# Keeping the split high and low weight halves in DRAM after the first block and reloading them in later blocks, with new raw-buffer, ring and semaphore accounting

A Trainium2 kernel in raw Bass, reviewed for correctness before it was run.

## The reference

~~~python
import jax, jax.numpy as jnp
from jax import lax
import numpy as np
D_MODEL = 1024
BATCH = 1
SEQ = 4096
DEPTH = 1
CHUNK = 64
GLA_WIDTH = D_MODEL // 2
GLA_HEADS = 4
GLA_DV = GLA_WIDTH // GLA_HEADS
GLA_DK = GLA_DV // 2
GLA_KW = GLA_HEADS * GLA_DK
GLA_LOWRANK = 16
GLA_GATE_NORM = 16.0
HG_WIDTH = D_MODEL // 2
HG_EXPAND = 128
HG_HEADS = HG_WIDTH // HG_EXPAND
HG_DK = HG_EXPAND
HG_DV = HG_WIDTH // HG_HEADS
IN_WIDTHS = [GLA_KW, GLA_KW, GLA_WIDTH, GLA_WIDTH, GLA_LOWRANK,
             HG_WIDTH, HG_WIDTH, HG_WIDTH, HG_WIDTH, 2 * D_MODEL]
IN_TOTAL = int(sum(IN_WIDTHS))
IN_SPLITS = [int(s) for s in np.cumsum(IN_WIDTHS)[:-1]]
EPS = 1e-6
LB_FLOOR = 1e-30
kernel_name = "hybrid_gla_hgrn2_chunk_causal_adaln"
def rms_norm(x, w):
    xf = x.astype(jnp.float32)
    y = xf * lax.rsqrt(jnp.mean(xf * xf, axis=-1, keepdims=True) + EPS)
    return (y * w.astype(jnp.float32)).astype(x.dtype)
def chunk_gated_state(q, k, v, log_decay):
    B, S, H, dk = q.shape
    dv = v.shape[-1]
    N = S // CHUNK
    qc = q.reshape(B, N, CHUNK, H, dk)
    kc = k.reshape(B, N, CHUNK, H, dk).astype(jnp.float32)
    vc = v.reshape(B, N, CHUNK, H, dv).astype(jnp.float32)
    G = jnp.cumsum(log_decay.reshape(B, N, CHUNK, H, dk).astype(jnp.float32), axis=2)
    G_end = G[:, :, -1]
    k_dec = kc * jnp.exp(G_end[:, :, None] - G)
    dS = jnp.einsum('bnlhk,bnlhv->nbhkv', k_dec, vc)
    A = jnp.exp(jnp.transpose(G_end, (1, 0, 2, 3)))
    def step(S_prev, inp):
        a, d = inp
        S_new = a[..., None] * S_prev + d
        return S_new, S_new
    S0 = jnp.zeros((B, H, dk, dv), jnp.float32)
    _, S_all = lax.scan(step, S0, (A, dS))
    o = jnp.einsum('bnlhk,nbhkv->bnlhv', qc.astype(jnp.float32), S_all)
    return o.reshape(B, S, H, dv).astype(v.dtype)
def setup_inputs(seed: int = 0) -> dict:
    key = jax.random.key(seed)
    ks = jax.random.split(key, 16)
    D = D_MODEL
    nrm = jax.random.normal
    f32 = jnp.float32
    return {
        "x": nrm(ks[0], (BATCH, SEQ, D), f32),
        "c": nrm(ks[1], (BATCH, D), f32),
        "norm_w": 1.0 + 0.02 * nrm(ks[2], (DEPTH, D), f32),
        "ada_w": nrm(ks[3], (DEPTH, D, 3 * D), f32) * D ** -0.5,
        "ada_b": 0.02 * nrm(ks[4], (DEPTH, 3 * D), f32),
        "w_in": nrm(ks[5], (DEPTH, D, IN_TOTAL), f32) * D ** -0.5,
        "gla_wa2": nrm(ks[6], (DEPTH, GLA_LOWRANK, GLA_KW), f32) * GLA_LOWRANK ** -0.5,
        "gla_ba": 0.1 * nrm(ks[7], (DEPTH, GLA_KW), f32),
        "gla_norm_w": 1.0 + 0.02 * nrm(ks[8], (DEPTH, GLA_DV), f32),
        "hgrn_gamma": nrm(ks[9], (DEPTH, HG_WIDTH), f32),
        "hgrn_norm_w": 1.0 + 0.02 * nrm(ks[10], (DEPTH, HG_DV), f32),
        "merge_b": 0.02 * nrm(ks[11], (DEPTH, 2 * D), f32),
        "w_up_gla": nrm(ks[12], (DEPTH, GLA_WIDTH, D), f32) * GLA_WIDTH ** -0.5,
        "w_up_hgrn": nrm(ks[13], (DEPTH, HG_WIDTH, D), f32) * HG_WIDTH ** -0.5,
        "w_out": nrm(ks[14], (DEPTH, D, D), f32) * D ** -0.5,
        "final_norm_w": 1.0 + 0.02 * nrm(ks[15], (D,), f32),
    }
def reference(x, c, norm_w, ada_w, ada_b, w_in, gla_wa2, gla_ba, gla_norm_w, hgrn_gamma,
              hgrn_norm_w, merge_b, w_up_gla, w_up_hgrn, w_out, final_norm_w):
    B, S, _ = x.shape
    sm = jax.nn.softmax(hgrn_gamma.astype(jnp.float32), axis=0)
    lower_bounds = jnp.cumsum(sm, axis=0) - sm[0]
    c_act = jax.nn.silu(c)
    for l in range(DEPTH):
        mod = c_act @ ada_w[l] + ada_b[l]
        shift, scale, gate = jnp.split(mod, 3, axis=-1)
        h = rms_norm(x, norm_w[l]) * (1.0 + scale[:, None]) + shift[:, None]
        p = h @ w_in[l]
        gq, gk, gv, gz, glr, hq, hf, hi, hz, mg = jnp.split(p, IN_SPLITS, axis=-1)
        log_a = jax.nn.log_sigmoid((glr @ gla_wa2[l] + gla_ba[l]).astype(jnp.float32)) / GLA_GATE_NORM
        o_g = chunk_gated_state(
            (gq * GLA_DK ** -0.5).reshape(B, S, GLA_HEADS, GLA_DK),
            gk.reshape(B, S, GLA_HEADS, GLA_DK),
            gv.reshape(B, S, GLA_HEADS, GLA_DV),
            log_a.reshape(B, S, GLA_HEADS, GLA_DK))
        o_g = rms_norm(o_g, gla_norm_w[l]) * jax.nn.silu(gz.reshape(B, S, GLA_HEADS, GLA_DV))
        o_g = o_g.reshape(B, S, GLA_WIDTH)
        lb = jnp.clip(lower_bounds[l], 0.0, 1.0 - 1e-6)
        zf = hf.astype(jnp.float32)
        log_f = jnp.logaddexp(jnp.log(jnp.maximum(lb, LB_FLOOR)),
                              jnp.log1p(-lb) + jax.nn.log_sigmoid(zf))
        k_h = ((1.0 - lb) * jax.nn.sigmoid(-zf)).astype(x.dtype)
        o_h = chunk_gated_state(
            (jax.nn.silu(hq) * HG_DK ** -0.5).reshape(B, S, HG_HEADS, HG_DK),
            k_h.reshape(B, S, HG_HEADS, HG_DK),
            hi.reshape(B, S, HG_HEADS, HG_DV),
            log_f.reshape(B, S, HG_HEADS, HG_DK))
        o_h = rms_norm(o_h, hgrn_norm_w[l]) * jax.nn.silu(hz.reshape(B, S, HG_HEADS, HG_DV))
        o_h = o_h.reshape(B, S, HG_WIDTH)
        g_a, g_b = jnp.split(jax.nn.sigmoid(mg + merge_b[l]), 2, axis=-1)
        m = g_a * (o_g @ w_up_gla[l]) + g_b * (o_h @ w_up_hgrn[l])
        x = x + gate[:, None] * (m @ w_out[l])
    return rms_norm(x, final_norm_w)
_drawn_inputs = setup_inputs
def setup_inputs(seed=0):
    import zlib
    import numpy as np
    out = dict(_drawn_inputs(seed))
    spreads = {}
    factors = {'norm_w': 4.44,
     'gla_ba': 2.875,
     'gla_norm_w': 8.0,
     'hgrn_norm_w': 8.0,
     'merge_b': 8.0,
     'final_norm_w': 2.846}
    for name, (base, spread) in spreads.items():
        noise = np.random.default_rng([zlib.crc32(name.encode()), seed]).standard_normal(out[name].shape)
        drawn = base * np.exp(spread * noise) if base else spread * noise
        out[name] = __import__('jax').numpy.asarray(drawn.astype(out[name].dtype))
    for name, factor in factors.items():
        out[name] = (out[name] * factor).astype(out[name].dtype)
    return out
~~~

## The kernel before

This version passed the check below.

Parts that the change does not touch are left out, as marked.

~~~python
import concourse.bass as bass
from concourse import mybir
from contextlib import ExitStack
P = 128
D = 1024
KT = D // P
T = 512
NT = T // P
CHUNK = 64
NC_BLK = T // CHUNK
LR = 16
GKW = 256
GW = GKW + LR
HEADS = 4
EPS = 1e-6
RAW, RING = 4, 3
SLOT_W = 4 * GW
F0, GK0, I0, GV0, GQ0, HQ0, GZ0, HZ0, MG0 = 0, 4, 6, 10, 14, 16, 20, 24, 28
MG_SLOT, UP_SLOT, _s = {}, {}, MG0
for _j in range(KT):
    for _g in range(2):
        MG_SLOT[_s] = (_j, _g)
# ... lines 23 to 29 left out
SLOTS = OUT0 + 14
FEAT = [0, 4, 1, 5, 2, 6, 3, 7]
PRODUCTS = [("m", 0, 0, 0, True), ("m", 1, 0, 1, True), ("m", 1, 1, 2, True), ("s", 1, 1, 1, True),
            ("s", 0, 0, 0, False), ("s", 1, 0, 1, False), ("s", 0, 1, 0, False)]
B11, B21, T4, T1, T2, B22, T3 = 0, 2, 4, 6, 8, 10, 12
PIECES = 14
BANK_READ = {3: 2, 4: 4, 5: 8, 6: 10}
ADDS = {3: [(1, 0, 0, 0, 0), (1, 1, 1, 0, 0)],
# ... lines 38 to 40 left out
        9: [(0, 0, 0, 1, 0), (0, 1, 1, 1, 0)],
        11: [(1, 0, 0, 1, 9), (1, 1, 1, 1, 10)],
        13: [(0, 0, 2, 0, 5), (0, 0, 2, 1, 7), (0, 1, 3, 0, 6), (0, 1, 3, 1, 8)]}
ROWS_DONE = (11, 12, 14, 16)
UP_AT = {j: s for s, j in UP_SLOT.items()}
MG_AT = {v: s for s, v in MG_SLOT.items()}
STEP_AT = [GZ0 + i for i in range(8)]
OG_AT = [24, 24, 25, 26, 28, 28, 29, 29]
OT_AT = [28, 28, 28, 28, 29, 29, 30, 30]
XSQ_AT = [40, 40, 43, 44]
XR_AT = 48
X_SCALE_AT = [49, 60, 65, 65]
H_HIGH_AT = [49, 61, 65, 65]
H_LOW_AT = [50, 62, 65, 65]
assert SLOTS == 66 and SLOTS % RING == 0
RAW_AT = [s % RAW if s < 20 else (s - 20) % 3 if s < 26 else (s - 26) % RAW for s in range(SLOTS)]
RAW_NTH = [RAW_AT[:s].count(RAW_AT[s]) for s in range(SLOTS)]
RAW_NEXT = [next(n for n in range(s + 1, 2 * SLOTS) if RAW_AT[n % SLOTS] == RAW_AT[s]) for s in range(SLOTS)]
ADA_DVE = [5, 5, 6, 6, 8, 8]
ACT_LINKS, DVE_LINKS = 14, 19
def slot_width(s):
    return SLOT_W if GK0 <= s < I0 else 1024
class Signal:
    def __init__(self, sem, per, head=0):
        self.sem, self.per, self.head = sem, per, head
    def at(self, b, n):
        return b * self.per + (self.head + n)
def build(nc, x, xt, mod_in, cols, rows, w_stream, ada, out):
    fp32, f32r = mybir.dt.float32, mybir.dt.float32r
    ALU, ACT, AX = mybir.AluOpType, mybir.ActivationFunctionType, mybir.AxisListType
    NB = x.shape[0] // T
    ctx = ExitStack()
    with ctx:
        base = nc.sbuf_base
        top = [(base + 31) // 32 * 32]
        def sb(name, shape, dt, at=None):
            size = 4
            for n in shape[1:]:
                size *= n
            if at is None:
                at = top[0]
                top[0] = (at + size + 31) // 32 * 32
            return nc.alloc_sbuf_tensor_at(name, shape, dt, offset=at)
        def here():
            return top[0]
        def sem(name):
            return ctx.enter_context(nc.semaphore(name))
        def signal(name, per, head=0):
            return Signal(sem(name), per, head)
        h_at = here()
# ... lines 91 to 167 left out
        x_ss = sb("x_ss", [P, NT], fp32)
        x_rs = sb("x_rs", [P, NT], fp32)
        y_ss = sb("y_ss", [P, NT], fp32)
        y_rs = sb("y_rs", [P, NT], fp32)
        assert top[0] <= nc.sbuf_usable_end, (top[0], nc.sbuf_usable_end)
        def bank(name):
            return ctx.enter_context(nc.psum_tensor(name, [P, 512], fp32))
        A = [bank(f"A{i}") for i in range(4)]
        F = [bank(f"F{i}") for i in range(2)]
        R = [bank(f"R{i}") for i in range(2)]
        F_BANK = F + A[2:4]
        OUT_BANK = [A[0:2], A[2:4], F]
        O_BANK = {4: F[0], 5: F[1], 6: F[1], 7: R[0]}
        Y_BANK = [F[0], F[1], R[0], R[1]]
        OT_BANK = A + R + A[0:2]
        raw_in = [signal(f"raw_in{r}", RAW_AT.count(r) * 16) for r in range(RAW)]
        pieces = nc.dram_tensor("pieces", [PIECES, P, 1024], fp32, kind="Internal").ap()
        w_hi_done = signal("w_hi_done", SLOTS)
        w_split = signal("w_split", SLOTS)
        slot_done = signal("slot_done", SLOTS)
        a_done = signal("a_done", 18)
        f_copied = signal("f_copied", 4)
        gk_copied = signal("gk_copied", 4)
        i_copied = signal("i_copied", 4)
        gv_copied = signal("gv_copied", 4)
        z_sig = signal("z_sig", 8)
        z_used = signal("z_used", 8)
        gq_used = signal("gq_used", 2)
        hq_sig = signal("hq_sig", 4)
        hq_used = signal("hq_used", 4)
        mg_used = signal("mg_used", 16, 16)
        up_used = signal("up_used", 8)
        m_hi_done = signal("m_hi_done", 8)
        m_split = signal("m_split", 8)
# ... lines 202 to 249 left out
            sem("c_ready"), sem("mod_ready"))
        gla_open = sem("gla_open")
        act_pre, dve_pre, pool_pow = sem("act_pre"), sem("dve_pre"), sem("pool_pow")
        def wait_tile(eng, b, group, t, s):
            if t < 3:
                eng.wait_ge(a_done.sem, a_done.at(b, 3 * group + t + 1))
            else:
                eng.wait_ge(slot_done.sem, slot_done.at(b, s + 1))
        def pair(j, first):
            return gates[:, j - 2, :, :] if first and j >= 2 else xf[:, j % 2, :, :]
        def xy(t):
            return xy_[t // 2][:, t % 2, :]
        block = ctx.enter_context(nc.Block())
        @block.sync
        def _(sp):
            def load_w(s):
                r = RAW_AT[s]
                src = pieces[s - OUT0, :, :] if s >= OUT0 else w_stream[s, :, 0:slot_width(s)]
                sp.dma_start(w_raw[:, r, 0:slot_width(s)], src).then_inc(raw_in[r].sem, 16)
            def load_x(nb, t):
                sp.dma_start(xn[:, t % 2, :],
                             x[bass.ds(nb * T + t * P, P), :]).then_inc(xn_in[t % 2].sem, 16)
            def load_first_x(t):
                sp.dma_start(x_first[:, t, :], x[t * P:(t + 1) * P, :]).then_inc(first_x_in[t], 16)
            def load_pair(nb, j, first=False):
                sp.dma_start(pair(j, first), xt[bass.ds(nb * P, P), j * 2 * T:(j + 1) * 2 * T]
                             .rearrange("p (k n) -> p k n", k=2)).then_inc(
                                 first_xf_in[j] if first else xf_in[j % 2].sem, 16)
            def load_ada(n):
                for half in range(2):
                    ks = slice(4 * half, 4 * half + 4)
                    sp.dma_start(ada_w[n][:, ks, :], ada[n, :, half * 2048:(half + 1) * 2048]
                                 .rearrange("p (k n) -> p k n", k=4)).then_inc(ada_in[n][half], 16)
            def load_row(dst, at, signals=const_in):
                sp.dma_start(dst, rows[0:1, at:at + dst.shape[1]].partition_broadcast(P)
                             .rearrange("p a n -> p (a n)")).then_inc(signals, 16)
            sp.sem_inc(out_stored.sem, 64)
            sp.dma_start(col[:, :], cols[:, :]).then_inc(col_in, 16)
            load_ada(0)
            load_row(row_bc[:, 0, :], 0, gamma_in)
# ... lines 290 to 300 left out
            load_w(3)
            sp.wait_ge(x_sq.sem, x_sq.at(0, 4))
            load_ada(4)
            load_row(gate_bc[:, :], 1792 + 2 * D, gate_b_in)
            load_row(ba_bc, 512)
            load_row(fnw_bc[:, :], 768)
            for t in range(NT):
                sp.dma_start(wa2[32 * t:32 * t + LR, :], mod_in[:, :]).then_inc(const_in, 16)
            def store_out(b, since):
                for t in range(NT):
                    sp.wait_ge(y_ready.sem, y_ready.at(b, since + t + 1))
                    sp.dma_start(out[bass.ds(b * T + (since + t) * P, P), :], xy(t)).then_inc(out_stored.sem, 16)
            def body(b, last, first=False):
                for s in range(SLOTS):
                    if first and s == 0:
                        sp.wait_ge(ada_pe, 4)
                        sp.wait_ge(modT, 4)
                        load_ada(5)
                    if not (last and RAW_NEXT[s] >= SLOTS):
                        sp.wait_ge(w_split.sem, w_split.at(b, s + 1))
                        if RAW_NEXT[s] == OUT0:
                            sp.wait_ge(pieces_out, PIECES * 16)
                        load_w(RAW_NEXT[s] % SLOTS)
                    if s in (37, 38) and not last:
                        load_x(b + 1, s - 37)
                    if s == 43 and not last:
                        for t in (2, 3):
                            sp.wait_ge(x_sq.sem, x_sq.at(b + 1, t - 1))
                            load_x(b + 1, t)
                    if s in (50, 51) and not last:
                        sp.wait_ge(x_sq.sem, x_sq.at(b + 1, s - 47))
                        load_pair(b + 1, s - 50)
                    if s in (54, 65) and not last:
                        n = 1 if s == 54 else 2
                        sp.wait_ge(h_split.sem, h_split.at(b + 1, n))
                        load_pair(b + 1, n + 1)
                    if s in (54, 56):
                        if s == 54:
                            sp.wait_ge(up_used.sem, up_used.at(b, 8))
                        for t in (0, 1) if s == 54 else (2, 3):
                            if s == 56:
                                sp.wait_ge(s_lo_done.sem, s_lo_done.at(b, t - 1))
                            sp.dma_start(xy(t), x[bass.ds(b * T + t * P, P), :]).then_inc(xy_in[t // 2].sem, 16)
                    if s == 3 and not first:
                        store_out(b, -NT)
                if last:
                    store_out(b, 0)
            for b in range(NB):
                body(b, b == NB - 1, first=(b == 0))
            sp.wait_ge(out_stored.sem, out_stored.at(NB, 0))
        @block.gpsimd
        def _(pool):
            links = [0]
            def link(ins):
                links[0] += 1
                ins.then_inc(pool_link, 1)
                pool.wait_ge(pool_link, links[0])
            link(nc.gpsimd.memset(ident[:, :], 0.0))
            link(nc.gpsimd.affine_select(out=ident[:, :], in_=ident[:, :], compare_op=ALU.not_equal, fill=1.0,
# ... lines 360 to 376 left out
            pw = [0]
            def inverse_root(dst, src, ready):
                k = dst.shape[1]
                nc.gpsimd.tensor_tensor(dst, src, eps_t[:, 0:k], ALU.add).then_inc(pool_pow, 1)
                pw[0] += 1
                pool.wait_ge(pool_pow, pow_base(pw[0]))
                nc.gpsimd.tensor_tensor(dst, dst, mhalf[:, 0:k], ALU.pow).then_inc(ready.sem, 1)
            pow_base = lambda n: n
            def x_tile(nb, t):
                pool.wait_ge(x_sq.sem, x_sq.at(nb, t + 1))
                inverse_root(x_rs[:, t:t + 1], x_ss[:, t:t + 1], x_rstd)
            for t in range(NT):
                x_tile(0, t)
            head = pw[0]
            PER = 8 + 2 * NT
            def out_pieces():
                G = nc.gpsimd.tensor_tensor
# ... lines 394 to 398 left out
                def store(i, piece):
                    stored[0] += 1
                    pool.dma_start(pieces[piece, :, :], w_b[:, i, :]).then_inc(pieces_out, 16)
                def gated(i, q):
                    pool.wait_ge(b_in[i], 16 * (q + 1))
# ... lines 404 to 406 left out
                for q in range(2):
                    if q == 0:
                        pool.wait_ge(ada_pe, 5)
                    else:
                        pool.wait_ge(pieces_out, 16 * stored[0])
                    for i, part in ((0, 0), (2, 2), (3, 6), (1, 4)):
                        pool.dma_start(w_b[:, i, :], w_stream[OUT0 + part + q, :, 0:1024]).then_inc(b_in[i], 16)
                    if q == 0:
                        pool.wait_ge(mg_used.sem, 16)
# ... lines 416 to 418 left out
                    gated(1, q)
                    pool.wait_ge(pieces_out, 16 * stored[0])
                    done(G(w_b[:, 0, :], w_b[:, 1, :], w_b[:, 0, :], ALU.subtract))
                    store(0, T1 + q)
# ... lines 423 to 429 left out
            def m_sums(b, jp):
                G = nc.gpsimd.tensor_tensor
# ... lines 432 to 435 left out
                pool.wait_ge(m_link.sem, m_link.at(b, 3 * jp + 1))
                G(a[:, late], a[:, early], a[:, late], ALU.subtract).then_inc(m_link.sem, 1)
                pool.wait_ge(m_link.sem, m_link.at(b, 3 * jp + 2))
                G(a[:, early], c[:, late], a[:, early], ALU.subtract).then_inc(m_link.sem, 1)
                pool.wait_ge(m_link.sem, m_link.at(b, 3 * jp + 3))
                G(c[:, early], c[:, early], a[:, early], ALU.subtract).then_inc(s_sum.sem, 1)
            def body(b, last, first=False):
                nonlocal pow_base
# ... lines 444 to 457 left out
                for t in range(NT):
                    pool.wait_ge(y_sq.sem, y_sq.at(b, t + 1))
                    inverse_root(y_rs[:, t:t + 1], y_ss[:, t:t + 1], y_rstd)
            for b in range(NB):
                body(b, b == NB - 1, first=(b == 0))
        @block.scalar
        def _(act):
            AF = nc.scalar.activation
            link_at = [None, 0, 0]
            def link(ins):
                link_at[1] += 1
                ins.then_inc(act_link, 1)
                act.wait_ge(act_link, link_at[0] * ACT_LINKS + (link_at[2] + link_at[1])
                            if link_at[0] is not None else link_at[1])
            def split_hi(b, s):
                r = RAW_AT[s]
                act.wait_ge(raw_in[r].sem, raw_in[r].at(b, (RAW_NTH[s] + 1) * 16))
                n = slot_width(s)
                AF(w_hi[:, s % RING, 0:n], w_raw[:, r, 0:n], ACT.Copy).then_inc(w_hi_done.sem, 1)
            def x_square(nb, t, first=False):
                if first:
                    act.wait_ge(first_x_in[t], 16)
                else:
                    act.wait_ge(xn_in[t % 2].sem, xn_in[t % 2].at(nb, (t // 2 + 1) * 16))
                if t:
                    act.wait_ge(x_sq.sem, x_sq.at(nb, t))
                link(AF(h_tmp[:, :, :].rearrange("p a n -> p (a n)"), x_first[:, t, :] if first else xn[:, t % 2, :],
                        ACT.Square, scale=D ** -0.5, accum_out=x_ss[:, t:t + 1]))
                nc.scalar.activation(small[:, 0:1], x_ss[:, t:t + 1], ACT.Copy).then_inc(x_sq.sem, 1)
            def h_high(nb, j, first=False):
                act.wait_ge(x_scaled.sem, x_scaled.at(nb, j + 1))
                for kk in range(2):
                    k = 2 * j + kk
                    last = AF(h_hi[:, k, :], pair(j, first)[:, kk, :], ACT.Identity, bias=s_col[:, k:k + 1])
# ... lines 492 to 496 left out
            for n in range(4):
# ... lines 498 to 504 left out
                act.wait_ge(ada_pe, n + 1)
                AF(mod_row[:, n * 512:(n + 1) * 512], A[n][:, :], ACT.Copy).then_inc(mod_copied, 1)
            split_hi(0, 0)
            act.wait_ge(mod_ready, 1)
# ... lines 509 to 519 left out
            def y_square(b, t):
                act.wait_ge(y_add.sem, y_add.at(b, ROWS_DONE[t]))
                link(AF(h_tmp[:, :, :].rearrange("p a n -> p (a n)"), xy(t), ACT.Square, scale=D ** -0.5,
                        accum_out=y_ss[:, t:t + 1]))
                nc.scalar.activation(small[:, 1:2], y_ss[:, t:t + 1], ACT.Copy).then_inc(y_sq.sem, 1)
            def s_high(b, jp):
                if jp < 3:
# ... lines 527 to 530 left out
                AF(s_hi[:, two, :].rearrange("p k n -> p (k n)"), m_raw[:, two, :].rearrange("p k n -> p (k n)"),
                   ACT.Copy).then_inc(s_hi_done.sem, 1)
            def body(b, last):
                link_at[0], link_at[1] = b, 0
                for s in range(SLOTS):
                    if s == F0 + 3:
                        for t in range(NT):
                            wait_tile(act, b, 0, t, s)
                            AF(z_f[:, t, :], F_BANK[t][:, :], ACT.Copy).then_inc(f_copied.sem, 1)
                    if s == GK0 + 1:
                        for t in range(NT):
                            wait_tile(act, b, 1, t, s)
                            AF(lr[:, t, 0:LR], A[t][:, GKW:GW], ACT.Copy)
                            AF(gk[:, t, :], A[t][:, 0:GKW], ACT.Copy).then_inc(gk_copied.sem, 1)
                    if s == I0 + 3:
                        for t in range(NT):
                            wait_tile(act, b, 2, t, s)
                            AF(v_h[:, t, :], A[t][:, :], ACT.Copy).then_inc(i_copied.sem, 1)
                    if s == GV0 + 3:
                        for t in range(NT):
                            wait_tile(act, b, 3, t, s)
                            AF(v_g[:, t, :], A[t][:, :], ACT.Copy).then_inc(gv_copied.sem, 1)
                    for fam, at in ((0, GZ0 + 3), (1, HZ0 + 3)):
                        if s == at:
                            if fam:
                                act.wait_ge(og_ready.sem, og_ready.at(b, 4))
                            for t in range(NT):
# ... lines 558 to 560 left out
                                AF(v_g[:, t, :], A[t][:, :], ACT.Sigmoid).then_inc(z_sig.sem, 1)
                    act.wait_ge(slot_done.sem, slot_done.at(b, s + 1))
                    if GQ0 <= s < HQ0:
                        n = s - GQ0
                        AF(q_g[:, n, :], F[n % 2][:, :], ACT.Copy, scale=0.125).then_inc(gq_used.sem, 1)
                    if HQ0 <= s < GZ0:
                        n = s - HQ0
                        if n >= 2:
                            act.wait_ge(hq_used.sem, hq_used.at(b, n - 1))
                        AF(gates[:, 0, n % 2, :], F[n % 2][:, :], ACT.Sigmoid).then_inc(hq_sig.sem, 1)
                    if s in MG_SLOT:
                        j, g = MG_SLOT[s]
                        if j >= 2 and g == 0:
                            act.wait_ge(m_split.sem, m_split.at(b, j - 1))
                        AF(gates[:, j % 2, g, :], F[g][:, :], ACT.Sigmoid,
                           bias=merge_b[:, g * KT + FEAT[j]:g * KT + FEAT[j] + 1]).then_inc(mg_used.sem, 1)
                    if not (last and s + RING >= SLOTS):
                        split_hi(b if s + RING < SLOTS else b + 1, (s + RING) % SLOTS)
                    if s in UP_SLOT:
                        j = UP_SLOT[s]
                        act.wait_ge(up_used.sem, up_used.at(b, j + 1))
                        AF(m_hi[:, j, :], m_raw[:, j, :], ACT.Copy).then_inc(m_hi_done.sem, 1)
                    for jp, at in ((0, OUT0 - 1), (1, OUT0 - 1), (2, OUT0), (3, OUT0 + 1)):
                        if s == at:
                            s_high(b, jp)
                    if s == OUT0 + 12:
                        for t in (0, 1):
                            y_square(b, t)
                    if s == 4:
                        act.wait_ge(f_copied.sem, f_copied.at(b, 4))
                        link(AF(flat(t1), flat(z_f), ACT.Abs))
                    if s == 5:
                        link(AF(flat(t1), flat(t1), ACT.Exp, scale=-1.0))
# ... lines 594 to 600 left out
                    if s == 7:
                        act.wait_ge(lrT_done.sem, lrT_done.at(b, 1))
                        act.wait_ge(out_stored.sem, out_stored.at(b, 0))
                        AF(lrT[:, :], R[0][:, 0:P], ACT.Copy).then_inc(lrT_copied.sem, 1)
                    if s == 12:
                        act.wait_ge(log_f_ready.sem, log_f_ready.at(b, 1))
                        AF(flat(lf_hi), flat(z_f), ACT.Copy).then_inc(lf_hi_done.sem, 1)
                    if s == 13:
                        act.wait_ge(log_a_ready.sem, log_a_ready.at(b, 1))
                        AF(flat(la_hi), flat(y_g), ACT.Copy).then_inc(la_hi_done.sem, 1)
                    if s == 11:
                        act.wait_ge(y_added.sem, y_added.at(b, 1))
# ... lines 613 to 637 left out
                    for i in range(8):
                        if s == STEP_AT[i] + 1:
                            fam, t = divmod(i, 4)
                            if i == 0:
                                act.wait_ge(out_stored.sem, out_stored.at(b, 0))
                                act.wait_ge(pieces_out, PIECES * 16)
                            act.wait_ge(o_done.sem, o_done.at(b, i + 1))
                            if fam == 0:
# ... lines 646 to 650 left out
                            else:
                                AF(o_tm[:, t, 512:1024], O_BANK[i][:, :], ACT.Copy).then_inc(o_copied.sem, 1)
                            act.wait_ge(o_copied.sem, o_copied.at(b, i + 1))
                            if i:
# ... lines 655 to 676 left out
                        for t in (2, 3):
                            y_square(b, t)
                assert last or link_at[1] == ACT_LINKS, f"ACT_LINKS {link_at[1]}"
            for b in range(NB):
                body(b, b == NB - 1)
        @block.vector
        def _(dve):
            V = nc.vector
            link_at = [None, 0, 0]
            def link(ins):
                link_at[1] += 1
                ins.then_inc(dve_link, 1)
                dve.wait_ge(dve_link, link_at[0] * DVE_LINKS + (link_at[2] + link_at[1])
                            if link_at[0] is not None else link_at[1])
            def split_lo(b, s):
                dve.wait_ge(w_hi_done.sem, w_hi_done.at(b, s + 1))
                n = slot_width(s)
                V.tensor_tensor(w_lo[:, s % RING, 0:n], w_raw[:, RAW_AT[s], 0:n],
                                w_hi[:, s % RING, 0:n].bitcast(fp32), ALU.subtract).then_inc(w_split.sem, 1)
            def root_diagonals(nb):
                dve.wait_ge(x_rstd.sem, x_rstd.at(nb, NT))
                for t in range(NT):
                    last = V.tensor_scalar(h_tmp[:, t, :], ident[:, :], x_rs[:, t:t + 1], None, ALU.mult)
                last.then_inc(x_diag.sem, 1)
            def x_scale(nb, j, first=False):
                tiles = pair(j, first)
                dve.wait_ge(first_xf_in[j] if first else xf_in[j % 2].sem,
                            16 if first else xf_in[j % 2].at(nb, (j // 2 + 1) * 16))
                if j == 0:
                    dve.wait_ge(xr_done.sem, xr_done.at(nb, 1))
                for kk in range(2):
                    k = 2 * j + kk
                    last = V.scalar_tensor_tensor(out=tiles[:, kk, :], in0=tiles[:, kk, :],
                                                  scalar=a_col[:, k:k + 1], in1=R[0][:, :],
# ... lines 711 to 745 left out
            dve.wait_ge(gamma_in, 16)
            V.tensor_tensor(c2, c1, c1, ALU.subtract).then_inc(dve_pre, 1)
            ada_partial(1)
            dve.wait_ge(act_pre, 2)
# ... lines 750 to 807 left out
            def body(b, last, first=False):
                link_at[0], link_at[1] = b, 0
                for s in range(SLOTS):
                    if s in (GZ0 + 3, HZ0 + 3):
                        fam = (s - GZ0) // 4
                        for t in range(NT):
                            dve.wait_ge(z_sig.sem, z_sig.at(b, 4 * fam + t + 1))
                            V.tensor_tensor(v_g[:, t, :], A[t][:, :], v_g[:, t, :],
                                            ALU.mult).then_inc(z_used.sem, 1)
                    dve.wait_ge(slot_done.sem, slot_done.at(b, s + 1))
                    if HQ0 <= s < GZ0:
                        n = s - HQ0
                        dve.wait_ge(hq_sig.sem, hq_sig.at(b, n + 1))
                        V.scalar_tensor_tensor(out=q_h[:, n, :], in0=F[n % 2][:, :], scalar=float(P) ** -0.5,
                                               in1=gates[:, 0, n % 2, :], op0=ALU.mult,
                                               op1=ALU.mult).then_inc(hq_used.sem, 1)
                    if s in UP_SLOT:
                        j = UP_SLOT[s]
                        dve.wait_ge(mg_used.sem, mg_used.at(b, 2 * j + 2))
                        for g in range(2):
                            ins = V.tensor_tensor(gates[:, j % 2, g, :], gates[:, j % 2, g, :],
                                                  A[2 * (j % 2) + g][:, :], ALU.mult)
                            if g:
                                link(ins)
                        V.tensor_tensor(m_raw[:, j, :], gates[:, j % 2, 0, :], gates[:, j % 2, 1, :],
                                        ALU.add).then_inc(up_used.sem, 1)
                    if s == SLOTS - 1:
                        bank_adds(b, s - OUT0)
                    if not (last and s + RING >= SLOTS):
                        split_lo(b if s + RING < SLOTS else b + 1, (s + RING) % SLOTS)
                    if first and s in (1, 3):
                        gate_partial(s // 2)
                    if first and s in (5, 7):
                        gate_column(s // 7)
                    if s in UP_SLOT:
                        dve.wait_ge(m_hi_done.sem, m_hi_done.at(b, j + 1))
                        V.tensor_tensor(m_lo[:, j, :], m_raw[:, j, :], m_hi[:, j, :].bitcast(fp32),
                                        ALU.subtract).then_inc(m_split.sem, 1)
                    if s == OUT0 - 1:
                        dve.wait_ge(m_split.sem, m_split.at(b, 8))
                        early, late = slice(0, T // 2), slice(T // 2, T)
                        one_, two_ = m_raw[:, 6, :], m_raw[:, 7, :]
                        for n, (to, x0, x1, op) in enumerate((
                                (two_[:, late], one_[:, late], two_[:, late], ALU.add),
                                (one_[:, late], one_[:, early], one_[:, late], ALU.subtract),
                                (one_[:, early], two_[:, late], one_[:, early], ALU.subtract))):
                            V.tensor_tensor(to, x0, x1, op).then_inc(sum_link.sem, 1)
                            dve.wait_ge(sum_link.sem, sum_link.at(b, n + 1))
                        V.tensor_tensor(two_[:, early], two_[:, early], one_[:, early],
                                        ALU.subtract).then_inc(last_sum.sem, 1)
                    for jp, at in ((0, OUT0), (1, OUT0), (2, OUT0 + 1), (3, OUT0 + 2)):
                        if s == at:
                            two = slice(2 * jp, 2 * jp + 2)
                            dve.wait_ge(s_hi_done.sem, s_hi_done.at(b, jp + 1))
                            V.tensor_tensor(s_lo[:, two, :], m_raw[:, two, :], s_hi[:, two, :].bitcast(fp32),
                                            ALU.subtract).then_inc(s_lo_done.sem, 1)
                    if s - OUT0 in ADDS and s < SLOTS - 1:
                        bank_adds(b, s - OUT0)
# ... lines 866 to 873 left out
                    if s == 8:
                        V.tensor_tensor(t1[:, :, :], z_f[:, :, :], over_tiles(c1, 512),
                                        ALU.subtract).then_inc(f_dve.sem, 1)
                        link(V.tensor_tensor(z_f[:, :, :], z_f[:, :, :], over_tiles(c1, 512), ALU.max))
                    if s == 11:
# ... lines 879 to 881 left out
                    if s == 12:
                        dve.wait_ge(lf_hi_done.sem, lf_hi_done.at(b, 1))
                        V.tensor_tensor(lf_lo[:, :, :], z_f[:, :, :], lf_hi[:, :, :].bitcast(fp32),
                                        ALU.subtract).then_inc(lf_split.sem, 1)
                    if s == 13:
                        dve.wait_ge(la_hi_done.sem, la_hi_done.at(b, 1))
                        V.tensor_tensor(la_lo[:, :, :], y_g[:, :, :], la_hi[:, :, :].bitcast(fp32),
                                        ALU.subtract).then_inc(la_split.sem, 1)
                    if s == 9:
                        dve.wait_ge(y_done.sem, y_done.at(b, 1))
# ... lines 892 to 894 left out
                    if s == 12:
                        dve.wait_ge(g_act.sem, g_act.at(b, 1))
                        V.scalar_tensor_tensor(out=y_g[:, :, :], in0=y_g[:, :, :], scalar=0.0, in1=t3[:, :, :],
                                               op0=ALU.min, op1=ALU.subtract).then_inc(log_a_ready.sem, 1)
                    if s in (14, 15):
                        for t in (0, 1) if s == 14 else (2, 3):
                            dve.wait_ge(grev_h_done.sem, grev_h_done.at(b, t + 1))
                            dve.wait_ge(a_h_exp.sem, a_h_exp.at(b, t + 1))
                            V.scalar_tensor_tensor(out=pk[:, t, :], in0=R[t % 2][:, :], scalar=keep[:, 0:1],
                                                   in1=pk[:, t, :], op0=ALU.mult,
                                                   op1=ALU.subtract).then_inc(grev_h_used.sem, 1)
                    if s == 17:
                        dve.wait_ge(kexp_g.sem, kexp_g.at(b, 2))
# ... lines 908 to 959 left out
                    for i in range(8):
                        if s == OT_AT[i]:
# ... lines 962 to 964 left out
                            V.scalar_tensor_tensor(
# ... lines 966 to 968 left out
                                in1=o_hi[:, 4 * fam:4 * fam + 4, frames].bitcast(fp32),
                                op0=ALU.mult, op1=ALU.subtract).then_inc(o_split.sem, 1)
                    if not last:
                        if s == XR_AT - 1:
# ... lines 973 to 989 left out
        def _(pe):
            mm, tr = nc.tensor.matmul, nc.tensor.transpose
            ADA_BANK = A + F
# ... lines 993 to 1024 left out
            PASSES = ((0, 0), (0, 1), (1, 0))
            h_, w_, o_, m_, s_ = (h_hi, h_lo), (w_hi, w_lo), (o_hi, o_lo), (m_hi, m_lo), (s_hi, s_lo)
            def token_major(b, s, part, parts, k_per, width, src, free, free_n=(1, 2, 3, 4), banks=A):
                if s < GK0:
                    pe.wait_ge(h_split.sem, h_split.at(b, s + 1))
                for t in range(NT):
# ... lines 1031 to 1041 left out
                    if t == NT - 1:
                        last.then_inc(slot_done.sem, 1)
                    elif part == parts - 1:
                        last.then_inc(a_done.sem, 1)
            def feature_major(b, s, dst):
                for k in range(KT):
                    for n, (iw, ia) in enumerate(PASSES):
                        last = mm(dst[:, :], w_[iw][:, s % RING, k * P:(k + 1) * P], h_[ia][:, k, :],
                                  start=(k == 0 and n == 0), stop=(k == KT - 1 and n == 2))
                last.then_inc(slot_done.sem, 1)
            def slot(b, s):
                if s == 19:
                    pe.wait_ge(a_h_in.sem, a_h_in.at(b, 64))
                    pe.wait_ge(a_g_in.sem, a_g_in.at(b, 64))
                    pe.wait_ge(kexp_g.sem, kexp_g.at(b, 2))
                pe.wait_ge(w_split.sem, w_split.at(b, s + 1))
                if s < GK0:
                    token_major(b, s, s - F0, 4, 2, 512, h_, y_add, (-11, -10, -5, -4), F_BANK)
                elif s < I0:
                    token_major(b, s, s - GK0, 2, 4, GW, h_, f_copied, (0, 0, 3, 4))
                elif s < GV0:
                    token_major(b, s, s - I0, 4, 2, 512, h_, gk_copied)
                elif s < GQ0:
                    token_major(b, s, s - GV0, 4, 2, 512, h_, i_copied)
                elif s < HQ0:
                    n = s - GQ0
                    if n == 0:
                        pe.wait_ge(y_added.sem, y_added.at(b, 1))
                    feature_major(b, s, F[n])
                elif s < GZ0:
                    n = s - HQ0
# ... lines 1073 to 1088 left out
                elif s in UP_SLOT:
# ... lines 1090 to 1094 left out
                    for g in range(2):
                        for k in range(HEADS):
                            for n, (iw, ia) in enumerate(PASSES):
                                kk = 4 * g + k
                                last = mm(A[2 * (j % 2) + g][:, :], w_[iw][:, s % RING, kk * P:(kk + 1) * P],
                                          o_[ia][:, kk, :], start=(k == 0 and n == 0),
                                          stop=(k == HEADS - 1 and n == 2))
                    last.then_inc(slot_done.sem, 1)
                else:
                    n, q = divmod(s - OUT0, 2)
# ... lines 1105 to 1116 left out
                    for tt in range(2):
                        at = half * (T // 2) + tt * P
                        for kk in range(2):
                            for n_, (ia, iw) in enumerate(PASSES):
                                last = mm(OUT_BANK[pair_][tt][:, :], src[ia][:, 2 * (2 * q + kk) + f, at:at + P],
                                          w_[iw][:, s % RING, kk * 512:(kk + 1) * 512],
                                          start=(fresh and q == 0 and kk == 0 and n_ == 0),
                                          stop=(q == 1 and kk == 1 and n_ == 2), skip_group_check=True)
                    last.then_inc(slot_done.sem, 1)
            def increments(b, i):
                fam, t = divmod(i, 4)
# ... lines 1128 to 1279 left out
def kernel(**inputs):
# ... lines 1281 to 1286 left out
    for name, a in layout(np, inp).items():
        a = np.ascontiguousarray(a)
        arrays[f"in_{name}"] = a
        aps[name] = nc.dram_tensor(f"in_{name}", a.shape, mybir.dt.from_np(a.dtype), kind="ExternalInput").ap()
    out = nc.dram_tensor("result", list(aps["x"].shape), mybir.dt.float32, kind="ExternalOutput").ap()
# ... lines 1292 to 1295 left out
~~~

## The change

The weights are the same for all eight sequence blocks, so the ScalarE/VectorE split of each slot into a high and a low f32r half need only be done once. During block 0 the sync queue stores both halves of slots 3 to 51 into an internal DRAM tensor `halves`. Blocks 1 to 7 load them straight back into the `w_hi`/`w_lo` ring, which frees ScalarE and VectorE of 49 splits per block. Only slots 0 to 2 and the 14 output pieces still pass through `w_raw`, numbered by one running use count `USE`, and the sync engine's prefetch points move three slots earlier to match its new pace.

~~~diff
--- before.py
+++ after.py
@@ -52,11 +52,17 @@
 X_SCALE_AT = [49, 60, 65, 65]
 H_HIGH_AT = [49, 61, 65, 65]
 H_LOW_AT = [50, 62, 65, 65]
 assert SLOTS == 66 and SLOTS % RING == 0
-RAW_AT = [s % RAW if s < 20 else (s - 20) % 3 if s < 26 else (s - 26) % RAW for s in range(SLOTS)]
-RAW_NTH = [RAW_AT[:s].count(RAW_AT[s]) for s in range(SLOTS)]
-RAW_NEXT = [next(n for n in range(s + 1, 2 * SLOTS) if RAW_AT[n % SLOTS] == RAW_AT[s]) for s in range(SLOTS)]
+BLOCKS = 8
+KEPT = range(RING, OUT0)
+def from_raw(b, s):
+    return b == 0 or s not in KEPT
+USES = [(b, s) for b in range(BLOCKS) for s in range(SLOTS) if from_raw(b, s)]
+USE = {v: u for u, v in enumerate(USES)}
+def kept_nth(b, s):
+    per = len([n for n in KEPT if n % RING == s % RING])
+    return (b - 1) * per + (s - RING) // RING
 ADA_DVE = [5, 5, 6, 6, 8, 8]
 ACT_LINKS, DVE_LINKS = 14, 19
 def slot_width(s):
     return SLOT_W if GK0 <= s < I0 else 1024
@@ -68,8 +74,9 @@
 def build(nc, x, xt, mod_in, cols, rows, w_stream, ada, out):
     fp32, f32r = mybir.dt.float32, mybir.dt.float32r
     ALU, ACT, AX = mybir.AluOpType, mybir.ActivationFunctionType, mybir.AxisListType
     NB = x.shape[0] // T
+    assert NB == BLOCKS
     ctx = ExitStack()
     with ctx:
         base = nc.sbuf_base
         top = [(base + 31) // 32 * 32]
@@ -179,12 +186,14 @@
         OUT_BANK = [A[0:2], A[2:4], F]
         O_BANK = {4: F[0], 5: F[1], 6: F[1], 7: R[0]}
         Y_BANK = [F[0], F[1], R[0], R[1]]
         OT_BANK = A + R + A[0:2]
-        raw_in = [signal(f"raw_in{r}", RAW_AT.count(r) * 16) for r in range(RAW)]
+        raw_in = [sem(f"raw_in{r}") for r in range(RAW)]
+        halves_in = [sem(f"halves_in{r}") for r in range(RING)]
+        halves_kept = sem("halves_kept")
+        halves = nc.dram_tensor("halves", [len(KEPT), 2, P, SLOT_W], fp32, kind="Internal").ap()
         pieces = nc.dram_tensor("pieces", [PIECES, P, 1024], fp32, kind="Internal").ap()
-        w_hi_done = signal("w_hi_done", SLOTS)
-        w_split = signal("w_split", SLOTS)
+        w_hi_done, w_split = sem("w_hi_done"), sem("w_split")
         slot_done = signal("slot_done", SLOTS)
         a_done = signal("a_done", 18)
         f_copied = signal("f_copied", 4)
         gk_copied = signal("gk_copied", 4)
@@ -261,12 +270,22 @@
             return xy_[t // 2][:, t % 2, :]
         block = ctx.enter_context(nc.Block())
         @block.sync
         def _(sp):
-            def load_w(s):
-                r = RAW_AT[s]
+            def load_w(u):
+                s, r = USES[u][1], u % RAW
                 src = pieces[s - OUT0, :, :] if s >= OUT0 else w_stream[s, :, 0:slot_width(s)]
-                sp.dma_start(w_raw[:, r, 0:slot_width(s)], src).then_inc(raw_in[r].sem, 16)
+                sp.dma_start(w_raw[:, r, 0:slot_width(s)], src).then_inc(raw_in[r], 16)
+            def keep_halves(s):
+                n = slot_width(s)
+                for i, part in ((0, w_hi), (1, w_lo)):
+                    sp.dma_start(halves[s - RING, i, :, 0:n],
+                                 part[:, s % RING, 0:n].bitcast(fp32)).then_inc(halves_kept, 16)
+            def load_halves(s):
+                n = slot_width(s)
+                for i, part in ((0, w_hi), (1, w_lo)):
+                    sp.dma_start(part[:, s % RING, 0:n].bitcast(fp32),
+                                 halves[s - RING, i, :, 0:n]).then_inc(halves_in[s % RING], 16)
             def load_x(nb, t):
                 sp.dma_start(xn[:, t % 2, :],
                              x[bass.ds(nb * T + t * P, P), :]).then_inc(xn_in[t % 2].sem, 16)
             def load_first_x(t):
@@ -315,22 +334,32 @@
                     if first and s == 0:
                         sp.wait_ge(ada_pe, 4)
                         sp.wait_ge(modT, 4)
                         load_ada(5)
-                    if not (last and RAW_NEXT[s] >= SLOTS):
-                        sp.wait_ge(w_split.sem, w_split.at(b, s + 1))
-                        if RAW_NEXT[s] == OUT0:
-                            sp.wait_ge(pieces_out, PIECES * 16)
-                        load_w(RAW_NEXT[s] % SLOTS)
-                    if s in (37, 38) and not last:
-                        load_x(b + 1, s - 37)
-                    if s == 43 and not last:
+                    if from_raw(b, s):
+                        u = USE[b, s]
+                        sp.wait_ge(w_split, u + 1)
+                        if first and s in KEPT:
+                            keep_halves(s)
+                        if u + RAW < len(USES):
+                            if USES[u + RAW] == (0, OUT0):
+                                sp.wait_ge(pieces_out, PIECES * 16)
+                            load_w(u + RAW)
+                    if not first and s + RING in KEPT:
+                        if (b, s) == (1, 0):
+                            sp.wait_ge(halves_kept, len(KEPT) * 32)
+                        sp.wait_ge(slot_done.sem, slot_done.at(b, s + 1))
+                        load_halves(s + RING)
+                    early = 0 if first else 3
+                    if s + early in (37, 38) and not last:
+                        load_x(b + 1, s + early - 37)
+                    if s + early == 43 and not last:
                         for t in (2, 3):
                             sp.wait_ge(x_sq.sem, x_sq.at(b + 1, t - 1))
                             load_x(b + 1, t)
-                    if s in (50, 51) and not last:
-                        sp.wait_ge(x_sq.sem, x_sq.at(b + 1, s - 47))
-                        load_pair(b + 1, s - 50)
+                    if s + early in (50, 51) and not last:
+                        sp.wait_ge(x_sq.sem, x_sq.at(b + 1, s + early - 47))
+                        load_pair(b + 1, s + early - 50)
                     if s in (54, 65) and not last:
                         n = 1 if s == 54 else 2
                         sp.wait_ge(h_split.sem, h_split.at(b + 1, n))
                         load_pair(b + 1, n + 1)
@@ -340,9 +369,9 @@
                         for t in (0, 1) if s == 54 else (2, 3):
                             if s == 56:
                                 sp.wait_ge(s_lo_done.sem, s_lo_done.at(b, t - 1))
                             sp.dma_start(xy(t), x[bass.ds(b * T + t * P, P), :]).then_inc(xy_in[t // 2].sem, 16)
-                    if s == 3 and not first:
+                    if s == 2 and not first:
                         store_out(b, -NT)
                 if last:
                     store_out(b, 0)
             for b in range(NB):
@@ -469,12 +498,15 @@
                 ins.then_inc(act_link, 1)
                 act.wait_ge(act_link, link_at[0] * ACT_LINKS + (link_at[2] + link_at[1])
                             if link_at[0] is not None else link_at[1])
             def split_hi(b, s):
-                r = RAW_AT[s]
-                act.wait_ge(raw_in[r].sem, raw_in[r].at(b, (RAW_NTH[s] + 1) * 16))
+                u = USE[b, s]
+                r = u % RAW
+                act.wait_ge(raw_in[r], 16 * (u // RAW + 1))
+                if b == 0 and s - RING in KEPT:
+                    act.wait_ge(halves_kept, 32 * (s - 2 * RING + 1))
                 n = slot_width(s)
-                AF(w_hi[:, s % RING, 0:n], w_raw[:, r, 0:n], ACT.Copy).then_inc(w_hi_done.sem, 1)
+                AF(w_hi[:, s % RING, 0:n], w_raw[:, r, 0:n], ACT.Copy).then_inc(w_hi_done, 1)
             def x_square(nb, t, first=False):
                 if first:
                     act.wait_ge(first_x_in[t], 16)
                 else:
@@ -573,10 +605,11 @@
                         if j >= 2 and g == 0:
                             act.wait_ge(m_split.sem, m_split.at(b, j - 1))
                         AF(gates[:, j % 2, g, :], F[g][:, :], ACT.Sigmoid,
                            bias=merge_b[:, g * KT + FEAT[j]:g * KT + FEAT[j] + 1]).then_inc(mg_used.sem, 1)
-                    if not (last and s + RING >= SLOTS):
-                        split_hi(b if s + RING < SLOTS else b + 1, (s + RING) % SLOTS)
+                    to = (b, s + RING) if s + RING < SLOTS else (b + 1, s + RING - SLOTS)
+                    if to in USE:
+                        split_hi(*to)
                     if s in UP_SLOT:
                         j = UP_SLOT[s]
                         act.wait_ge(up_used.sem, up_used.at(b, j + 1))
                         AF(m_hi[:, j, :], m_raw[:, j, :], ACT.Copy).then_inc(m_hi_done.sem, 1)
@@ -688,12 +721,13 @@
                 ins.then_inc(dve_link, 1)
                 dve.wait_ge(dve_link, link_at[0] * DVE_LINKS + (link_at[2] + link_at[1])
                             if link_at[0] is not None else link_at[1])
             def split_lo(b, s):
-                dve.wait_ge(w_hi_done.sem, w_hi_done.at(b, s + 1))
+                u = USE[b, s]
+                dve.wait_ge(w_hi_done, u + 1)
                 n = slot_width(s)
-                V.tensor_tensor(w_lo[:, s % RING, 0:n], w_raw[:, RAW_AT[s], 0:n],
-                                w_hi[:, s % RING, 0:n].bitcast(fp32), ALU.subtract).then_inc(w_split.sem, 1)
+                V.tensor_tensor(w_lo[:, s % RING, 0:n], w_raw[:, u % RAW, 0:n],
+                                w_hi[:, s % RING, 0:n].bitcast(fp32), ALU.subtract).then_inc(w_split, 1)
             def root_diagonals(nb):
                 dve.wait_ge(x_rstd.sem, x_rstd.at(nb, NT))
                 for t in range(NT):
                     last = V.tensor_scalar(h_tmp[:, t, :], ident[:, :], x_rs[:, t:t + 1], None, ALU.mult)
@@ -832,10 +866,11 @@
                         V.tensor_tensor(m_raw[:, j, :], gates[:, j % 2, 0, :], gates[:, j % 2, 1, :],
                                         ALU.add).then_inc(up_used.sem, 1)
                     if s == SLOTS - 1:
                         bank_adds(b, s - OUT0)
-                    if not (last and s + RING >= SLOTS):
-                        split_lo(b if s + RING < SLOTS else b + 1, (s + RING) % SLOTS)
+                    to = (b, s + RING) if s + RING < SLOTS else (b + 1, s + RING - SLOTS)
+                    if to in USE:
+                        split_lo(*to)
                     if first and s in (1, 3):
                         gate_partial(s // 2)
                     if first and s in (5, 7):
                         gate_column(s // 7)
@@ -1053,9 +1088,12 @@
                 if s == 19:
                     pe.wait_ge(a_h_in.sem, a_h_in.at(b, 64))
                     pe.wait_ge(a_g_in.sem, a_g_in.at(b, 64))
                     pe.wait_ge(kexp_g.sem, kexp_g.at(b, 2))
-                pe.wait_ge(w_split.sem, w_split.at(b, s + 1))
+                if from_raw(b, s):
+                    pe.wait_ge(w_split, USE[b, s] + 1)
+                else:
+                    pe.wait_ge(halves_in[s % RING], 32 * (kept_nth(b, s) + 1))
                 if s < GK0:
                     token_major(b, s, s - F0, 4, 2, 512, h_, y_add, (-11, -10, -5, -4), F_BANK)
                 elif s < I0:
                     token_major(b, s, s - GK0, 2, 4, GW, h_, f_copied, (0, 0, 3, 4))
~~~

## The check

The check is the build for the chip, then a run in the instruction-level simulator with its race detector on. The run must end, and the outputs must be finite and agree with the reference within bounds. The ways it can end:

A. it passes
B. a data race: two accesses to the same memory (SBUF, PSUM or DRAM) that nothing orders, a PSUM bank conflict among them
C. a semaphore race: a wait that different increments can meet, or an increment or clear that is not ordered with a wait and can change what the wait sees
D. deadlock or hang: instructions wait on each other for ever, whether the build finds the cycle, the simulator stops, or the run times out
E. NaN or inf turns up in an output or on the way
F. wrong values: finite, but they differ from the reference by more than the check allows
G. a read of memory that was never written or still holds another tile's data, or an access out of bounds
H. the build refuses the kernel: no space, an operand or instruction that the hardware rules do not allow, or a check of the builder such as low-precision accumulation
I. the chip stops the program with an error

## The review, before the run

Constants: `SLOTS == 66` gives OUT0 = 52. KEPT is 3..51 (49 slots), and `USES` has 66 + 7·17 = 185 entries. `assert NB == BLOCKS` holds (4096/512 = 8).

**Raw buffers.** Load u+4 goes into buffer u%4 after `sp.wait_ge(w_split, u + 1)`. ACT waits `16 * (u // RAW + 1)`. One load per buffer is in flight, each buffer has its own semaphore, and ACT and DVE visit uses in `USES` order. Safe. The old pattern with 3-cycles at slots 20..25 did not hide an alias on buffer 3: `RAW_NEXT[19]` is 29, so that buffer was refilled at once. It only made 66 slots wrap. The first load from `pieces` still waits for `PIECES * 16`.

**Reload, blocks 1 to 7.** `load_halves(s + RING)` follows `slot_done.at(b, s + 1)`, so PE has finished with the ring slot. PE waits `32 * (kept_nth(b, s) + 1)`. Per block, ring 0 has 17 kept slots and rings 1 and 2 have 16; `(s-3)//3` runs 0..16 and 0..15, so the counts match. Two DMAs share `halves_in[r]`, but the wait takes their full sum, and the next pair on that ring comes only after PE's slot. Safe. ACT's split of slot 52 over ring 1 follows `slot_done` of slot 49. Safe.

**DRAM `halves`.** The first read waits `len(KEPT) * 32` = 1568, which is every increment issued (49·2·16). Safe. The width of 1088 for GK slots fits `SLOT_W`.

**Store, block 0.** This deserves the least trust. `keep_halves(s)` issues two DMAs that read `w_hi` and `w_lo` at ring `s % 3`, all counting on the single `halves_kept`. Before ACT overwrites that ring slot, `split_hi` does `act.wait_ge(halves_kept, 32 * (s - 2 * RING + 1))`. For s = 6 that is 32, meant to be the two stores of slot 3.

SP issues the stores of slot 4 after `w_split` ≥ 5 and those of slot 5 after `w_split` ≥ 6. Neither waits for the stores of slot 3. The splits of slots 4 and 5 were released by slots 1 and 2, while ACT reaches the split of slot 6 only after slot 3. So six DMAs, worth 96 counts, can be in flight when the wait asks for 32.

The stores of slot 4 or 5 could supply those counts while slot 3's source is still being read. The Trainium skill's DMA page says one queue gives no completion order and asks for one semaphore per in-flight slot. In simulated time slot 3's stores probably finish long before, so the values would be right, but nothing proves it.

The same holds for every s from 6 to 54. Elsewhere the kernel separates such streams: `raw_in[r]`, `xn_in[t % 2]`, `xf_in[j % 2]`, `ada_in[n][half]`, `halves_in[r]`. Other visible DMA counters that are shared, such as `out_stored` and `pieces_out`, are waited on at the sum of what has been issued.

**Hangs.** ACT needs keep(s) before split s+3, and SP issues keep(s) before its later waits at s = 43, 48, 50 and 51. At block s = 40 SP waits for `x_sq` from ACT's slot 40, with halves up to 43 already issued. At `s == 2`, `store_out` blocks with halves up to 5 loaded; `y_ready` must not need slot 6. That code is not shown, but it would be unusual.

**Lost ordering.** `load_x` in later blocks now follows `slot_done` rather than `w_split`. The earlier users of that memory appear to be the x pairs, covered by `h_split` → PE → `slot_done`, and `q_h`, which PE last reads before that `slot_done`. Pair loads still wait `x_sq`.

**Dtypes.** DMAs use `.bitcast(fp32)` on both sides, so no cast is asked of the sync queue and the rounded bits are kept. A builder rule on who may write f32r operands is a small risk.

**Numerics.** The same bits reach PE, so no change is expected.

Chances: A 22%, B 7%, C 59%, D 4%, E 0.5%, F 1%, G 1%, H 5%, I 0.5%.

Forecast: C

## The result

The version failed with a semaphore race.

~~~text
SemaphoreRace: Activation (I-2769) waits for semaphore $107 halves_kept >= 32, which can be met by SP (I-170) (incremented it to 16), SP (I-171) (incremented it to 32) and also by SP (I-174) (incremented it to 48), SP (I-175) (incremented it to 64): on hardware the wait may pass after either.
~~~

## The repair

A later version passed the same check. Against the failing version:

~~~diff
--- before.py
+++ after.py
@@ -183,19 +183,19 @@
         F = [bank(f"F{i}") for i in range(2)]
         R = [bank(f"R{i}") for i in range(2)]
         F_BANK = F + A[2:4]
         OUT_BANK = [A[0:2], A[2:4], F]
         O_BANK = {4: F[0], 5: F[1], 6: F[1], 7: R[0]}
         Y_BANK = [F[0], F[1], R[0], R[1]]
         OT_BANK = A + R + A[0:2]
         raw_in = [sem(f"raw_in{r}") for r in range(RAW)]
         halves_in = [sem(f"halves_in{r}") for r in range(RING)]
-        halves_kept = sem("halves_kept")
+        halves_kept = [sem(f"halves_kept{r}") for r in range(RING)]
         halves = nc.dram_tensor("halves", [len(KEPT), 2, P, SLOT_W], fp32, kind="Internal").ap()
         pieces = nc.dram_tensor("pieces", [PIECES, P, 1024], fp32, kind="Internal").ap()
         w_hi_done, w_split = sem("w_hi_done"), sem("w_split")
         slot_done = signal("slot_done", SLOTS)
         a_done = signal("a_done", 18)
         f_copied = signal("f_copied", 4)
         gk_copied = signal("gk_copied", 4)
         i_copied = signal("i_copied", 4)
         gv_copied = signal("gv_copied", 4)
@@ -273,19 +273,19 @@
         def _(sp):
             def load_w(u):
                 s, r = USES[u][1], u % RAW
                 src = pieces[s - OUT0, :, :] if s >= OUT0 else w_stream[s, :, 0:slot_width(s)]
                 sp.dma_start(w_raw[:, r, 0:slot_width(s)], src).then_inc(raw_in[r], 16)
             def keep_halves(s):
                 n = slot_width(s)
                 for i, part in ((0, w_hi), (1, w_lo)):
                     sp.dma_start(halves[s - RING, i, :, 0:n],
-                                 part[:, s % RING, 0:n].bitcast(fp32)).then_inc(halves_kept, 16)
+                                 part[:, s % RING, 0:n].bitcast(fp32)).then_inc(halves_kept[s % RING], 16)
             def load_halves(s):
                 n = slot_width(s)
                 for i, part in ((0, w_hi), (1, w_lo)):
                     sp.dma_start(part[:, s % RING, 0:n].bitcast(fp32),
                                  halves[s - RING, i, :, 0:n]).then_inc(halves_in[s % RING], 16)
             def load_x(nb, t):
                 sp.dma_start(xn[:, t % 2, :],
                              x[bass.ds(nb * T + t * P, P), :]).then_inc(xn_in[t % 2].sem, 16)
             def load_first_x(t):
@@ -340,19 +340,20 @@
                         sp.wait_ge(w_split, u + 1)
                         if first and s in KEPT:
                             keep_halves(s)
                         if u + RAW < len(USES):
                             if USES[u + RAW] == (0, OUT0):
                                 sp.wait_ge(pieces_out, PIECES * 16)
                             load_w(u + RAW)
                     if not first and s + RING in KEPT:
                         if (b, s) == (1, 0):
-                            sp.wait_ge(halves_kept, len(KEPT) * 32)
+                            for r in range(RING):
+                                sp.wait_ge(halves_kept[r], 32 * len([n for n in KEPT if n % RING == r]))
                         sp.wait_ge(slot_done.sem, slot_done.at(b, s + 1))
                         load_halves(s + RING)
                     early = 0 if first else 3
                     if s + early in (37, 38) and not last:
                         load_x(b + 1, s + early - 37)
                     if s + early == 43 and not last:
                         for t in (2, 3):
                             sp.wait_ge(x_sq.sem, x_sq.at(b + 1, t - 1))
                             load_x(b + 1, t)
@@ -497,19 +498,19 @@
                 link_at[1] += 1
                 ins.then_inc(act_link, 1)
                 act.wait_ge(act_link, link_at[0] * ACT_LINKS + (link_at[2] + link_at[1])
                             if link_at[0] is not None else link_at[1])
             def split_hi(b, s):
                 u = USE[b, s]
                 r = u % RAW
                 act.wait_ge(raw_in[r], 16 * (u // RAW + 1))
                 if b == 0 and s - RING in KEPT:
-                    act.wait_ge(halves_kept, 32 * (s - 2 * RING + 1))
+                    act.wait_ge(halves_kept[s % RING], 32 * (s // RING - 1))
                 n = slot_width(s)
                 AF(w_hi[:, s % RING, 0:n], w_raw[:, r, 0:n], ACT.Copy).then_inc(w_hi_done, 1)
             def x_square(nb, t, first=False):
                 if first:
                     act.wait_ge(first_x_in[t], 16)
                 else:
                     act.wait_ge(xn_in[t % 2].sem, xn_in[t % 2].at(nb, (t // 2 + 1) * 16))
                 if t:
                     act.wait_ge(x_sq.sem, x_sq.at(nb, t))
~~~

## Why

In block 0 the sync queue stores every kept slot with `keep_halves(s)`. This issues two DMAs, each ending in `.then_inc(halves_kept, 16)`. All 49 slots, 3 to 51, count on this one semaphore.

ScalarE must not overwrite a ring slot of `w_hi` before the store has read it. The guard in `split_hi` is `act.wait_ge(halves_kept, 32 * (s - 2 * RING + 1))`. The first slot with `s - RING in KEPT` is s = 6, where the bound is 32 · (6 − 6 + 1) = 32. That is the wait in the message.

SP's first two increments of `halves_kept` are the stores of slot 3, which bring it to 16 and 32. The next two are the stores of slot 4, at 48 and 64. These match the two pairs in the message in value and in order.

Nothing puts slot 4's stores after the wait. SP issues them after `sp.wait_ge(w_split, u + 1)` with u = 4. ScalarE runs the split of slot 4 in its trip s = 1, because a trip splits `s + RING`. The split of slot 6 comes only in trip s = 3. Slot 4's halves can therefore be ready, and their stores in flight, before ScalarE reaches the wait. SP does not wait for slot 3's stores in between. A count of 32 may then consist partly of slot 4's completions, so it does not prove that slot 3's halves have been read.

By the same reading slot 5's stores may also be in flight, since that split is made in trip s = 2. The message does not name them, and the evidence does not settle why. By count, the waits for s = 6 to 53 share the fault. At s = 54 the bound is 32 · 49 = 1568, the sum of all stores, so that wait is sound. Only one report is printed, so the later waits are judged from the code alone.

The repair gives each ring position its own semaphore: `halves_kept = [sem(f"halves_kept{r}") for r in range(RING)]`. Stores count on `halves_kept[s % RING]`, and the guard becomes `act.wait_ge(halves_kept[s % RING], 32 * (s // RING - 1))`.

For s = 6 the guard waits for 32 on ring 0, where only slot 3 has stored. The next stores on ring 0 are slot 6's. They need `w_split` to reach 7, which needs `split_lo` of slot 6, which needs `w_hi_done` from the guarded `split_hi` itself. No later increment can precede the wait. The two DMAs of a pair still share a semaphore, which is harmless because the wait asks for their full sum.

The last bounds also fit. Slots 52, 53 and 54 wait for 512, 512 and 544, which are 16, 16 and 17 stored slots on rings 1, 2 and 0.

This is a cure: the count now identifies the stores whose source is about to be overwritten. The `w_lo` side follows, because `split_lo` waits for `w_hi_done`.

The change to SP's wait at `(b, s) == (1, 0)` only follows from the semaphore becoming a list. The old bound, `len(KEPT) * 32`, was already the sum of everything issued, so it was sound by count; no result for that wait in the failing version is shown. The use numbering, `load_halves`, `halves_in` and the earlier prefetch points are untouched by the repair, and the later version passes with them.

The printed evidence does not show whether the simulated values would have been wrong.

## On a chip

It could do harm, though no chip run is shown. The Trainium skill's page "DMA: Bandwidth & Descriptors" says that each engine adds its own +1, that nothing orders DMAs across the 16 engines, and that a wait on a semaphore shared by two DMAs in flight can pass before the first is done. Here `split_hi` could then overwrite `w_hi` while a slow engine is still reading slot 3, and blocks 1 to 7 would reload a corrupted half from `halves`.

## The review in hindsight

The forecast was right, and the step that decided it was "So six DMAs, worth 96 counts, can be in flight when the wait asks for 32." It evaluated the `split_hi` bound at its first use, s = 6. It then set the ScalarE trips that release the splits of slots 4 and 5 against the trip that reaches the wait. The tool's message names the same bound of 32 and the same first two pairs of stores.

One detail is off by one: "The same holds for every s from 6 to 54." At s = 54 the bound is 32 · (54 − 6 + 1) = 1568, which the review itself had counted as every increment issued, so no other increment can meet that wait. The faulty range ends at s = 53, where the bound is 1536 and slot 51's stores may still be in flight.

## What to carry to other kernels

When a DMA stream gains a wait on a partial count, list every DMA on that semaphore that can have been issued by then. If their sum exceeds the bound and the later ones were issued without waiting for the earlier ones, the wait does not say which of them finished, even when one queue issued them in order. With a semaphore per buffer slot, check that the next transfer on that slot can be issued only after the wait has passed. On a semaphore that several DMAs share, check that the bound is the sum of everything that can have been issued by then, unless the later ones were issued only after waiting for the earlier ones.
